# A change to a kernel

A Trainium2 kernel in Tile. Each change is traced through the code before it is run; then its result is given, and at the end why.

## The inputs

From the reference program:

~~~python
D_MODEL = 1024
BATCH = 1
SEQ = 512
DEPTH = 1
PLE_DIM = 256
CONV_WIDTH = 1024
CONV_K = 3
N_HEADS = 4
QK_DIM = 1024
V_DIM = 2048
DK = QK_DIM // N_HEADS
DV = V_DIM // N_HEADS
CHUNK = 64
EPS = 1e-6
SPLIT_SIZES = (CONV_WIDTH, CONV_WIDTH, CONV_WIDTH, CONV_WIDTH,
               QK_DIM, QK_DIM, V_DIM, V_DIM, V_DIM, N_HEADS, N_HEADS,
               D_MODEL, D_MODEL)
N_IN = sum(SPLIT_SIZES)
SPLIT_POINTS = tuple(int(s) for s in np.cumsum(SPLIT_SIZES)[:-1])
kernel_name = "hybrid_shortconv_mlstm_gated_merge"
_drawn_inputs = setup_inputs
def setup_inputs(seed: int = 0) -> dict:
    key = jax.random.key(seed)
    ks = jax.random.split(key, 16)
    nrm = jax.random.normal
    f32 = jnp.float32
    x = nrm(ks[0], (BATCH, SEQ, D_MODEL), f32)
    p = nrm(ks[1], (DEPTH, BATCH, SEQ, PLE_DIM), f32)
    g_mix = 1.0 + 0.02 * nrm(ks[2], (DEPTH, D_MODEL), f32)
    w_in = nrm(ks[3], (DEPTH, D_MODEL, N_IN), f32) * D_MODEL ** -0.5
    conv_w = nrm(ks[4], (DEPTH, CONV_K, CONV_WIDTH), f32) * CONV_K ** -0.5
    conv_b = 0.02 * nrm(ks[5], (DEPTH, CONV_WIDTH), f32)
    w_a_out = nrm(ks[6], (DEPTH, CONV_WIDTH, D_MODEL), f32) * CONV_WIDTH ** -0.5
    gb_noise = 0.1 * nrm(ks[7], (DEPTH, 2 * N_HEADS), f32)
    f_offset = jnp.concatenate([jnp.zeros((N_HEADS,), f32), jnp.linspace(3.0, 6.0, N_HEADS, dtype=f32)])
    b_gates = gb_noise + f_offset
    g_head = 1.0 + 0.02 * nrm(ks[8], (DEPTH, V_DIM), f32)
    w_b_out = nrm(ks[9], (DEPTH, V_DIM, D_MODEL), f32) * V_DIM ** -0.5
    w_o = nrm(ks[10], (DEPTH, D_MODEL, D_MODEL), f32) * D_MODEL ** -0.5
    g_ple = 1.0 + 0.02 * nrm(ks[11], (DEPTH, D_MODEL), f32)
    w_ple_gate = nrm(ks[12], (DEPTH, D_MODEL, D_MODEL), f32) * D_MODEL ** -0.5
    w_ple = nrm(ks[13], (DEPTH, PLE_DIM, D_MODEL), f32) * PLE_DIM ** -0.5
    g_final = 1.0 + 0.02 * nrm(ks[14], (D_MODEL,), f32)
    return {"x": x, "p": p, "g_mix": g_mix, "w_in": w_in, "conv_w": conv_w,
            "conv_b": conv_b, "w_a_out": w_a_out, "b_gates": b_gates,
            "g_head": g_head, "w_b_out": w_b_out, "w_o": w_o, "g_ple": g_ple,
            "w_ple_gate": w_ple_gate, "w_ple": w_ple, "g_final": g_final}
def setup_inputs(seed=0):
    import zlib
    import numpy as np
    out = dict(_drawn_inputs(seed))
    spreads = {}
    factors = {'g_mix': 4.185,
     'conv_b': 44.696,
     'g_head': 64.0,
     'g_ple': 64.0,
     'g_final': 8.251,
     'p': 8.0,
     'w_ple_gate': 8.0,
     'w_ple': 8.0}
    for name, (base, spread) in spreads.items():
        noise = np.random.default_rng([zlib.crc32(name.encode()), seed]).standard_normal(out[name].shape)
        drawn = base * np.exp(spread * noise) if base else spread * noise
        out[name] = __import__('jax').numpy.asarray(drawn.astype(out[name].dtype))
    for name, factor in factors.items():
        out[name] = (out[name] * factor).astype(out[name].dtype)
    return out
~~~

## The kernel

This version passes the check below.

~~~python
from collections import deque
from contextlib import ExitStack
import concourse.bass as bass
import concourse.tile as tile
from concourse import mybir
from concourse.masks import make_identity
from concourse._compat import with_exitstack
F32 = mybir.dt.float32
F32R = mybir.dt.float32r
AF = mybir.ActivationFunctionType
ALU = mybir.AluOpType
P = 128
S = 512
NT = S // P
D = 1024
KT = D // P
PLE = 256
NH = 4
DK = 256
DV = 512
EPS = 1e-6
NEG = -1e30
XA, BA, CA, ZA = 0, 1024, 2048, 3072
Q, K, V, O, ZB = 4096, 5120, 6144, 8192, 10240
IG, GA, GB = 12288, 12296, 13320
HC = 4
HH = HC // 2
CW = 512
NRAW = 4
@with_exitstack
def hybrid_block(ctx, tc, x, p, g_mix, w_in, conv_w, conv_b, w_a_out, b_gates, g_head,
                 w_b_out, w_o, g_ple, w_ple_gate, w_ple, g_final, out):
    nc = tc.nc
    act, dve, pool, pe = nc.scalar, nc.vector, nc.gpsimd, nc.tensor
    ET = mybir.EngineType
    ctx.enter_context(tc.manual_schedule(engines={ET.PE, ET.Activation, ET.DVE, ET.Pool}))
    const = ctx.enter_context(tc.tile_pool(name="const", bufs=1))
    wraw = ctx.enter_context(tc.tile_pool(name="wraw", bufs=NRAW))
    wsplit = ctx.enter_context(tc.tile_pool(name="wsplit", bufs=2))
    ps_mm = ctx.enter_context(tc.tile_pool(name="ps_mm", bufs=4, space=bass.MemoryType.PSUM))
    ps_x = ctx.enter_context(tc.tile_pool(name="ps_x", bufs=4, space=bass.MemoryType.PSUM))
    dram = ctx.enter_context(tc.tile_pool(name="dram", bufs=1, space=bass.MemoryType.DRAM))
    def open_pool(name, bufs=1, **kw):
        c = tc.tile_pool(name=name, bufs=bufs, reuse_waits="tile", **kw)
        return c, c.__enter__()
    def close(*cs):
        for c in cs:
            c.__exit__(None, None, None)
    w_in_v = w_in[0].rearrange("(kt p) n -> p kt n", p=P)
    w_a_v = w_a_out[0].rearrange("(kt p) n -> p kt n", p=P)
    w_b_v = w_b_out[0].rearrange("(kt p) n -> p kt n", p=P)
    w_o_v = w_o[0].rearrange("(kt p) n -> p kt n", p=P)
    w_pg_v = w_ple_gate[0].rearrange("(kt p) n -> p kt n", p=P)
    w_ple_v = w_ple[0].rearrange("(kt p) n -> p kt n", p=P)
    chunks, operands = [], []
    H2 = S // 2
    def chunk(view, k0, pieces):
        got, pos = [], 0
        for c, n in pieces:
            got.append((view[:, k0:k0 + HC, c:c + n], slice(0, HC), slice(pos, pos + n)))
            pos += n
        chunks.append(got)
        return len(chunks) - 1
    def block(view, pieces, halves=(0, HC)):
        for k0 in halves:
            operands.append((chunk(view, k0, pieces), []))
    def pair(view, c1, c2):
        b11, b21, b12, b22 = (chunk(view, k, [(c, CW)]) for c, k in ((c1, 0), (c1, HC), (c2, 0), (c2, HC)))
        operands.extend([(b11, [(b11, b12)]), (b21, [(b12, b22)]), (b11, [(b11, b22)]), (b22, []), (b11, [(b11, b21)]),
                         (b12, []), (b11, [])])
    chunks.append([(w_ple_v[:, k:k + 1, n * CW:(n + 1) * CW], slice(2 * n + k, 2 * n + k + 1), slice(0, CW))
                   for n in range(2) for k in range(2)])
    operands.append((0, []))
    CONV = [[(o + c * P, P) for o in (XA, CA, BA, ZA)] for c in range(KT)]
    block(w_in_v, CONV[0])
    pair(w_in_v, GB, GB + CW)
    for h in range(NH):
        block(w_in_v, [(Q + h * DK, DK), (K + h * DK, DK)])
        pair(w_in_v, V + h * DV, O + h * DV)
        if h % 2 == 0:
            pair(w_in_v, ZB + h * DV, ZB + (h + 1) * DV)
    pair(w_in_v, GA, GA + CW)
    for n in range(2):
        block(w_b_v, [(n * CW, CW)], range(0, 16, HC))
    for c in range(1, KT):
        block(w_in_v, CONV[c])
    for view in (w_a_v, w_o_v, w_pg_v):
        for n in range(2):
            block(view, [(n * CW, CW)])
    last_use = {}
    for i, (r, add) in enumerate(operands):
        last_use[r] = i
        for to, _ in add:
            last_use[to] = i
    state = {"raw": 0, "split": 0, "use": 0}
    raws, splits, pieces, active = {}, {}, deque(), []
    def load_raw(between=None):
        i = state["raw"]
        state["raw"] += 1
        raws[i] = wraw.tile([P, HC, CW], F32, name=f"wraw{i}", tag="wraw")
        for src, ks, cs in chunks[i]:
            nc.sync.dma_start(raws[i][:, ks, cs], src)
            if between:
                between = between()
    def load_free():
        while state["raw"] < len(chunks) and len(raws) < NRAW:
            load_raw()
    def split_tiles(i, h):
        parts = [wsplit.tile([P, HH, CW], F32R, name=f"w{u}{i}{h}", tag=f"w{u}{h}", align_bytes=256)
                 for u in ("hi", "lo")]
        splits.setdefault(i, []).append(parts)
        return raws[operands[i][0]][:, HH * h:HH * h + HH, :], *parts
    def split_half(i, h, e_lo=None):
        t, hi, lo = split_tiles(i, h)
        act.activation(hi, t, AF.Copy)
        (e_lo or dve).tensor_tensor(lo, t, hi.bitcast(F32), ALU.subtract)
        ks = slice(HH * h, HH * h + HH)
        for to, c in operands[i][1]:
            nc.gpsimd.dma_start(raws[to][:, ks, :], chunks[c][0][0][:, ks, :], accum_op=ALU.add)
        if h == 1:
            done(i)
    def done(i):
        for c in [c for c in raws if last_use[c] == i]:
            del raws[c]
        load_free()
    def queue_split():
        i = state["split"]
        if i < len(operands):
            state["split"] = i + 1
            pieces.extend((i, h) for h in range(2))
    def next_operand():
        i = state["use"]
        state["use"] += 1
        while pieces:
            split_half(*pieces.popleft())
        queue_split()
        got = splits.pop(i)
        return [[got[kt // HH][u][:, kt % HH, :] for kt in range(HC)] for u in range(2)]
    def tick():
        if pieces:
            split_half(*pieces.popleft())
        for g in list(active):
            if next(g, True):
                active.remove(g)
    def step(task=None):
        tick()
        if task is not None:
            active.append(task)
    def drain():
        while active:
            tick()
    def tasks(*parts):
        for f in parts:
            if f:
                f()
            yield
    def mm3(ps, a, b, first, last, **kw):
        pe.matmul(ps, lhsT=a[0], rhs=b[0], start=first, stop=False, **kw)
        pe.matmul(ps, lhsT=a[0], rhs=b[1], start=False, stop=False, **kw)
        pe.matmul(ps, lhsT=a[1], rhs=b[0], start=False, stop=last, **kw)
    def cut(hi, lo, src, scale=None):
        if scale is None:
            act.activation(hi, src, AF.Copy)
            dve.tensor_tensor(lo, src, hi.bitcast(F32), ALU.subtract)
        else:
            act.activation(hi, src, AF.Copy, scale=scale)
            dve.scalar_tensor_tensor(lo, src, scale, hi.bitcast(F32), ALU.mult, ALU.subtract)
    def newton(e, a, r):
        dve.tensor_tensor(e, a, r, ALU.mult)
        dve.tensor_tensor(e, e, r, ALU.mult)
        dve.tensor_scalar(e, e, -0.5, 1.5, ALU.mult, ALU.add)
    ident = const.tile([P, P], F32, name="ident")
    make_identity(nc, ident)
    cmask = const.tile([P, P], F32, name="cmask")
    pool.memset(cmask, 0.0)
    pool.affine_select(out=cmask, in_=cmask, compare_op=ALU.is_ge, fill=NEG, base=0,
                       pattern=[[1, P]], channel_multiplier=-1)
    mhalf = const.tile([P, NT], F32, name="mhalf")
    pool.memset(mhalf, -0.5)
    ones = const.tile([P, 1], F32, name="ones")
    dve.memset(ones, 1.0)
    nmr = const.tile([64, S], F32R, name="nmr", align_bytes=256)
    pool.memset(nmr.bitcast(F32), 0.0)
    sel = const.tile([64, NH, P], F32R, name="sel", align_bytes=256)
    pool.memset(sel.bitcast(F32), 0.0)
    ple_d = dram.tile([P, NT, D], F32, name="ple_d")
    yt_d = [[dram.tile([P, 4, S], F32, name=f"yt_d{h}{u}") for u in range(2)] for h in range(NH - 1)]
    ya_d = [dram.tile([P, S], F32, name=f"ya_d{u}") for u in range(2)]
    sg_d = [dram.tile([P, NT, CW], F32, name=f"sg_d{g}") for g in range(4)]
    z_d = {h: dram.tile([P, NT, DV], F32, name=f"z_d{h}") for h in (1, 3)}
    m_d = [dram.tile([P, NT, CW], F32, name=f"m_d{n}") for n in range(2)]
    hn_ctx, hnp = open_pool("hn", side="right")
    hn_hi = hnp.tile([P, KT, S], F32R, name="hn_hi", align_bytes=256)
    hn_lo = hnp.tile([P, KT, S], F32R, name="hn_lo", align_bytes=256)
    hn = (hn_hi, hn_lo)
    hs_ctx, hsp = open_pool("hs", side="right")
    hs = [[hsp.tile([P, HC, H2], F32R, name=f"hs{i}{u}", align_bytes=256) for u in range(2)] for i in range(4)]
    tp_ctx, tp = open_pool("temps")
    def temp(tag, name=None, dt=F32):
        return tp.tile([P, S], dt, name=name or tag, tag=tag, bufs={"c": 3}.get(tag, 2))
    def bank(m):
        return ps_mm.tile([P, S], F32, name="mm", tag=("ma", "mb")[m // 2], bufs=2)
    def block_fm(post=None):
        pss = [None] * 4
        for c in range(2):
            w = next_operand()
            for m in range(4):
                if c == 0:
                    pss[m] = bank(m)
                for kt in range(HC):
                    mm3(pss[m], [u[kt][:, m * P:(m + 1) * P] for u in w], [u[:, c * HC + kt, :] for u in hn],
                        c == 0 and kt == 0, c == 1 and kt == HC - 1)
                step(post(m, pss[m]) if c == 1 else None)
    def block_tm(lhs, post):
        pss = [None] * NT
        for c, (parts, k0) in enumerate(lhs):
            w = next_operand()
            for t in range(NT):
                if c == 0:
                    pss[t] = bank(t)
                for kt in range(HC):
                    mm3(pss[t], [u[:, k0 + kt, t * P:(t + 1) * P] for u in parts], [u[kt] for u in w],
                        c == 0 and kt == 0, c == len(lhs) - 1 and kt == HC - 1)
                step(post(t, pss[t]) if c == len(lhs) - 1 else None)
    def strassen(lhs, sink):
        acc, bb, cc, sn, sv = ([None, None] for _ in range(5))
        def product(j, banks, tag, task):
            w = next_operand()
            for i in range(2):
                if tag:
                    banks[i] = ps_mm.tile([P, CW], F32, name="mm", tag=tag, bufs=2)
                for kt in range(HC):
                    mm3(banks[i], [u[:, kt, i * P:(i + 1) * P] for u in lhs[j]], [u[kt] for u in w],
                        bool(tag) and kt == 0, kt == HC - 1, skip_group_check=not tag)
                step(task(i))
        def snap(to, i, tag, src, scale):
            to[i] = temp(tag)
            act.activation(to[i], src, AF.Copy, scale=scale)
        def out(u, v, op):
            c = temp("c")
            dve.tensor_tensor(c, u, v, op)
            return c
        def t1(i):
            snap(sn, i, "s", acc[i], 1.0)
            yield
        def t2(i):
            yield from sink(0, i, out(sn[i], bb[i], ALU.add))
        def t3(i):
            snap(sv, i, "v", cc[i], 1.0)
            yield
        def t5(i):
            snap(sn, i, "s", acc[i], -1.0)
            yield from sink(1, i, out(sn[i], cc[i], ALU.subtract))
        def t6(i):
            snap(sn, i, "s", acc[i], -1.0)
            yield from sink(1, 2 + i, out(sn[i], sv[i], ALU.subtract))
        product(0, acc, "ma", t1)
        product(1, bb, "mb", t2)
        product(2, cc, "mb", t3)
        product(3, cc, None, lambda i: None)
        product(4, acc, None, t5)
        product(5, acc, None, t6)
        product(6, acc, None, lambda i: sink(0, 2 + i, acc[i]))
    def conv_tasks(c, put):
        w = [cw[:, j * KT + c:j * KT + c + 1] for j in range(3)]
        t = {}
        def xa(ps):
            t["x"] = temp("e", "cx")
            act.activation(t["x"], ps, AF.Copy)
            yield
        def ca(ps):
            u, v = temp("c", "cu"), temp("c", "cv")
            t["v"] = v
            dve.tensor_tensor(u, t["x"], ps, ALU.mult)
            dve.tensor_scalar(v, u, w[2], None, ALU.mult)
            for j in range(2):
                n = S - 2 + j
                dve.scalar_tensor_tensor(v[:, S - n:], u[:, :n], w[j], v[:, S - n:], ALU.mult, ALU.add)
            yield
        def ba(ps):
            dve.scalar_tensor_tensor(t["v"], t["v"], cb[:, c:c + 1], ps, ALU.add, ALU.mult)
            yield
        def za(ps):
            z = temp("e", "cz")
            act.activation(z, ps, AF.Sigmoid)
            dve.tensor_tensor(z, z, ps, ALU.mult)
            pool.tensor_tensor(t["v"], t["v"], z, ALU.mult)
            yield
            put(t["v"])
        return lambda m, ps: (xa, ca, ba, za)[m](ps)
    start_ctx, sp = open_pool("start")
    pin = sp.tile([P, NT, PLE], F32, name="pin", tag="hsf0", align_bytes=256)
    def load_p(k):
        nc.sync.dma_start(pin[:, :, k * P:(k + 1) * P],
                          p[0, 0, :, k * P:(k + 1) * P].rearrange("(t p) c -> p t c", p=P))
    load_p(0)
    load_raw(lambda: load_p(1))
    pT = [sp.tile([P, 2, S], F32R, name=f"pT{i}", tag="pT" if i else "hsf1", align_bytes=256) for i in range(2)]
    wg = sp.tile([P, KT, P], F32R, name="wg", align_bytes=256)
    prow = sp.tile([64, P], F32, name="prow")
    wg_raw = sp.tile([P, KT, 2 * NH], F32, name="wg_raw")
    bg = sp.tile([NH, 2], F32, name="bg")
    ss = sp.tile([P, NT], F32, name="ss")
    tmp = [sp.tile([P, NT], F32, name=f"rtmp{i}") for i in range(3)]
    ples = [temp(u, f"ple{i}") for i, u in enumerate("ssvvccee")]
    xin = sp.tile([P, NT, D], F32, name="xin", tag="xin")
    hnf = sp.tile([P, KT, S], F32, name="hnf")
    sq = hnf[:, 0:2, :].rearrange("p k s -> p (k s)")
    for t in range(NT):
        nc.sync.dma_start(xin[:, t, :], x[0, t * P:(t + 1) * P, :])
    nc.sync.dma_start(prow[0:8, :], g_mix[0].rearrange("(c p) -> c p", p=P))
    nc.sync.dma_start(prow[8:32, :], conv_w[0].rearrange("j (c p) -> (j c) p", p=P))
    nc.sync.dma_start(prow[32:40, :], conv_b[0].rearrange("(c p) -> c p", p=P))
    nc.sync.dma_start(prow[40:56, :], g_head[0].rearrange("(c p) -> c p", p=P))
    nc.sync.dma_start(prow[56:64, :], g_ple[0].rearrange("(c p) -> c p", p=P))
    load_raw()
    nc.sync.dma_start(wg_raw, w_in_v[:, :, IG:IG + 2 * NH])
    nc.sync.dma_start(bg, b_gates[0].rearrange("(g h) -> h g", g=2))
    prm = const.tile([P, 64], F32, name="prm")
    gm = prm[:, 0:8]
    cw = prm[:, 8:32]
    cb = prm[:, 32:40]
    gh = prm[:, 40:56]
    gp = prm[:, 56:64]
    pool.memset(wg.bitcast(F32), 0.0)
    def turn_p(k):
        pt = ps_x.tile([P, S], F32, name="ptp", tag="x")
        for t in range(NT):
            pe.transpose(pt[:, t * P:(t + 1) * P], pin[:, t, k * P:(k + 1) * P], ident)
        return pt
    def square_x(t):
        act.activation(sq, xin[:, t, :], AF.Square, accum_out=ss[:, t:t + 1])
    def power_x(t):
        dve.tensor_scalar(tmp[0][:, t:t + 1], ss[:, t:t + 1], 1.0 / D, EPS, ALU.mult, ALU.add)
        pool.tensor_tensor(tmp[1][:, t:t + 1], tmp[0][:, t:t + 1], mhalf[:, :1], ALU.pow)
    def scale_x(t):
        a, r, e = (u[:, t:t + 1] for u in tmp)
        dve.scalar_tensor_tensor(e, r, a, r, ALU.mult, ALU.mult)
        dve.tensor_scalar(e, e, -0.5, 1.5, ALU.mult, ALU.add)
        dve.tensor_scalar(xin[:, t, :], xin[:, t, :], r, e, ALU.mult, ALU.mult)
    def turn_x(k):
        pt = ps_x.tile([P, S], F32, name="pt", tag="x")
        for t in range(NT):
            pe.transpose(pt[:, t * P:(t + 1) * P], xin[:, t, k * P:(k + 1) * P], ident)
        cut(hn_hi[:, k, :], hn_lo[:, k, :], pt, gm[:, k:k + 1])
        act.activation(hnf[:, k, :], pt, AF.Copy, scale=gm[:, k:k + 1])
    def keep_ple(t, n, ps, on_dve=False):
        u = ples[4 * n + t]
        if on_dve:
            dve.tensor_copy(u, ps)
        else:
            act.activation(u, ps, AF.Copy)
    for h in range(2):
        split_tiles(0, h)
    def split_quarter(q, e_lo):
        hi, lo = (u[:, q % HH, :] for u in splits[0][q // HH])
        raw = raws[0][:, q, :]
        act.activation(hi, raw, AF.Copy)
        e_lo.tensor_tensor(lo, raw, hi.bitcast(F32), ALU.subtract)
    for k in range(2):
        ptp = turn_p(k)
        split_quarter(k, dve)
        cut(pT[0][:, k, :], pT[1][:, k, :], ptp)
    split_quarter(2, pool)
    split_quarter(3, pool)
    state["split"] = 2
    del raws[0]
    for t in range(3):
        square_x(t)
    whi, wlo = ([splits[0][q // HH][u][:, q % HH, :] for q in range(4)] for u in range(2))
    state["use"] = 1
    splits.pop(0)
    def ple_part(ps, n, k, t):
        mm3(ps, [u[:, k, t * P:(t + 1) * P] for u in pT], [whi[2 * n + k], wlo[2 * n + k]], k == 0, k == 1)
    pss = [bank(t) for t in range(NT)]
    for k in range(2):
        for t in range(NT):
            ple_part(pss[t], 0, k, t)
    for t in range(3):
        keep_ple(t, 0, pss[t], True)
        if t < 2:
            power_x(t)
    keep_ple(3, 0, pss[3])
    square_x(3)
    scale_x(0)
    power_x(2)
    scale_x(1)
    power_x(3)
    scale_x(2)
    scale_x(3)
    pss = [bank(t) for t in range(NT)]
    for k, t in [(0, 0), (0, 1), (0, 2), (0, 3), (1, 0), (1, 1), (1, 2)]:
        ple_part(pss[t], 1, k, t)
    pt = ps_x.tile([P, S], F32, name="pt", tag="x")
    pe.transpose(pt[:, :64], prow, ident[:64, :64])
    dve.tensor_copy(prm, pt[:, :64])
    for t in range(2):
        keep_ple(t, 1, pss[t])
    split_half(1, 0, pool)
    for k in range(3):
        turn_x(k)
    ple_part(pss[3], 1, 1, 3)
    for t in range(2, NT):
        keep_ple(t, 1, pss[t])
    turn_x(3)
    split_half(1, 1, pool)
    for n in range(2):
        for t in range(NT):
            nc.sync.dma_start(ple_d[:, t, n * CW:(n + 1) * CW], ples[4 * n + t])
    load_free()
    pss = [bank(m) for m in range(4)]
    state["use"] = 2
    state["split"] = 3
    w = splits.pop(1)
    for h in range(2):
        for m in range(4):
            for kt in range(HH):
                mm3(pss[m], [u[:, kt, m * P:(m + 1) * P] for u in w[h]], [u[:, h * HH + kt, :] for u in hn],
                    h == 0 and kt == 0, False)
            if h == 0:
                turn_x(HC + m)
            elif m % 2:
                split_half(2, m // 2)
    for g in range(2):
        src = wg_raw[:, :, g * NH:(g + 1) * NH]
        dve.tensor_copy(wg[:, :, 32 * g:32 * g + NH], src)
        dve.tensor_tensor(wg[:, :, 64 + 32 * g:64 + 32 * g + NH], src,
                          wg[:, :, 32 * g:32 * g + NH].bitcast(F32), ALU.subtract)
    for r in (0, 32):
        dve.tensor_copy(sel[r:r + NH], ident[r:r + NH, r:r + NH].unsqueeze(2).broadcast_to([NH, NH, P]))
    psg = ps_x.tile([P, S], F32, name="psg", tag="x")
    for k in range(KT):
        pe.matmul(psg, lhsT=wg[:, k, :], rhs=hn_hi[:, k, :], start=k == 0, stop=False)
        pe.matmul(psg, lhsT=wg[:, k, :], rhs=hn_lo[:, k, :], start=False, stop=k == KT - 1)
    a11, a12 = (hnf[:, c * HC:(c + 1) * HC, :H2] for c in range(2))
    a21, a22 = (hnf[:, c * HC:(c + 1) * HC, H2:] for c in range(2))
    hsf = [sp.tile([P, HC, H2], F32, name=f"hsf{i}", tag=f"hsf{i}", align_bytes=256) for i in range(2)]
    def left(i, dst, u, v, op, scale=1.0):
        pool.tensor_tensor(dst, u, v, op)
        yield
        act.activation(hs[i][0], dst, AF.Copy, scale=scale)
        dve.scalar_tensor_tensor(hs[i][1], dst, scale, hs[i][0].bitcast(F32), ALU.mult, ALU.subtract)
    left_sums = [(0, hsf[0], a22, a21, ALU.subtract), (1, hsf[1], hsf[0], a11, ALU.add, -1.0),
                 (3, a12, hsf[1], a12, ALU.subtract), (2, a21, a11, a21, ALU.subtract)]
    hq = [[u[:, c * HC:(c + 1) * HC, v * H2:(v + 1) * H2] for u in hn] for c, v in ((0, 0), (1, 0), (1, 1))]
    hn_lhs = [hq[0], hq[1], hs[0], hs[3], hs[1], hs[2], hq[2]]
    def keep_ya(v):
        hi, lo = (temp("s", f"ya{u}", F32R) for u in range(2))
        cut(hi, lo, v)
        for i, u in enumerate((hi, lo)):
            nc.gpsimd.dma_start(ya_d[i], u.bitcast(F32))
    post = conv_tasks(0, keep_ya)
    w = next_operand()
    for m in range(4):
        for kt in range(HC):
            mm3(pss[m], [u[kt][:, m * P:(m + 1) * P] for u in w], [u[:, HC + kt, :] for u in hn],
                False, kt == HC - 1)
        step(post(m, pss[m]))
        active.append(left(*left_sums[m]))
        next(active[-1])
    rows = sp.tile([NH, 8, S], F32, name="rows", tag="xin")
    li, lf, la, u1, off, bcf, ul0f, mxf = (rows[:, i, :] for i in range(8))
    bc, ul0, mx, lfv = (u.rearrange("h (t l) -> h t l", l=P) for u in (bcf, ul0f, mxf, lf))
    PAIR = {(j, t): t * (t + 1) // 2 + j for t in range(NT) for j in range(t + 1)}
    ul = rows[:, 2:5, :].rearrange("h a b -> h (a b)").rearrange("h (n s) -> h n s", s=P)
    negm, mrow = li, lf
    carry = const.tile([NH, NT], F32, name="carry")
    def gate_rows():
        for g, dst in enumerate((li, lf)):
            act.activation(dst, psg[64 + 32 * g:64 + 32 * g + NH, :], AF.Identity, bias=bg[:, g:g + 1])
            dve.tensor_tensor(dst, dst, psg[32 * g:32 * g + NH, :], ALU.add)
        yield
        act.activation(la, lf, AF.Abs)
        act.activation(la, la, AF.Exp, scale=-1.0)
        yield
        dve.tensor_scalar(u1, la, 1.0, None, ALU.add)
        dve.scalar_tensor_tensor(off, u1, 1.0, la, ALU.subtract, ALU.subtract)
        act.activation(la, u1, AF.Ln)
        yield
        dve.scalar_tensor_tensor(lf, lf, 0.0, off, ALU.min, ALU.add)
        dve.tensor_tensor(lf, lf, la, ALU.subtract)
        yield
        for t in range(NT):
            dve.tensor_tensor_scan(bc[:, t, :], ones[:NH].broadcast_to([NH, P]), lfv[:, t, :], 0.0, ALU.mult, ALU.add)
        yield
        dve.tensor_tensor(ul0f, li, bcf, ALU.subtract)
        dve.tensor_copy(ul[:, 0, :], ul0[:, 0, :])
        yield
        for t in range(1, NT):
            tot = bc[:, t - 1, P - 1:P]
            n0, n1 = PAIR[(0, t - 1)], PAIR[(0, t)]
            dve.tensor_scalar(ul[:, n1:n1 + t, :], ul[:, n0:n0 + t, :], tot, None, ALU.add)
            dve.tensor_copy(ul[:, n1 + t, :], ul0[:, t, :])
            if t == 2:
                yield
        for t in range(NT):
            if t == 0:
                init = -3.0e38
            else:
                dve.tensor_tensor(carry[:, t:t + 1], mx[:, t - 1, P - 1:P], bc[:, t - 1, P - 1:P], ALU.add)
                init = carry[:, t:t + 1]
            dve.tensor_tensor_scan(mx[:, t, :], ul0[:, t, :], ul0[:, t, :], init, ALU.max, ALU.max)
            if t % 2:
                yield
        dve.tensor_scalar(negm, mxf, -1.0, None, ALU.mult)
        dve.tensor_copy(nmr[0:NH], negm)
        yield
        dve.tensor_tensor(nmr[32:32 + NH], negm, nmr[0:NH].bitcast(F32), ALU.subtract)
        dve.tensor_tensor(mrow, negm, bcf, ALU.subtract)
        yield
        ptc = ps_x.tile([P, S], F32, name="ptc", tag="x")
        for n in PAIR.values():
            pe.transpose(ptc[:, 4 * n:4 * n + 4], ul[:, n, :], ident[:NH, :NH])
        for t in range(NT):
            pe.transpose(ptc[:, 40 + 4 * t:44 + 4 * t], mrow[:, t * P:(t + 1) * P], ident[:NH, :NH])
        yield
        dve.tensor_copy(colsb, ptc[:, :56])
        act.activation(enm.rearrange("p t h -> p (t h)"), colsb[:, 40:], AF.Exp)
    colsb = const.tile([P, 56], F32, name="colsb")
    enm = const.tile([P, NT, NH], F32, name="enm")
    def sink_gate(g):
        def sink(n, t, src):
            sg = temp("e", "sg")
            act.activation(sg, src, AF.Sigmoid)
            nc.gpsimd.dma_start(sg_d[g + n][:, t, :], sg)
            yield
        return sink
    active.append(gate_rows())
    strassen(hn_lhs, sink_gate(0))
    drain()
    close(start_ctx)
    POFF = [0, 512, 896, 1152]
    T0 = [0, 128, 256, 384]
    def ptile(u, j, t):
        a = POFF[j] + (t - j) * P
        return u[:, a:a + P]
    def turn(h, y, to=None):
        yt = to or [hp.tile([P, 4, S], F32R, name=f"yc{u}", tag=f"vv{u}", align_bytes=256) for u in range(2)]
        pts = {}
        for i in range(3):
            for v in range(2 * i - 2, 2 * i) if i else ():
                cut(*[u[:, v, :] for u in yt], pts[v], gh[:, 4 * h + v:4 * h + v + 1])
            for v in range(2 * i, 2 * i + 2) if i < 2 else ():
                pts[v] = ps_x.tile([P, S], F32, name="pty", tag="x")
                for t in range(NT):
                    pe.transpose(pts[v][:, t * P:(t + 1) * P], y[:, t, v * P:(v + 1) * P], ident)
            if i < 2:
                yield
        if not to:
            for u in range(2):
                nc.gpsimd.dma_start(yt_d[h][u], yt[u].bitcast(F32))
    def scores(h, qk, pr, pp):
        pnb = ps_x.tile([P, S], F32, name="pnb", tag="x")
        pe.matmul(pnb, lhsT=sel[:, h, :], rhs=nmr, start=True, stop=True)
        yield
        negb = hq2.tile([P, S], F32, name="negb")
        act.activation(negb, pnb, AF.Copy)
        negd = hq2.tile([P, NT, P], F32, name="negd")
        dve.tensor_tensor(negd, negb.rearrange("p (t l) -> p t l", l=P),
                          cmask.unsqueeze(1).broadcast_to([P, NT, P]), ALU.add)
        sc, e = {}, {}
        for k in range(NT + 3):
            if k < NT:
                t0 = min(T0[k], 256)
                sc[k] = ps_x.tile([P, S], F32, name="sc", tag="x")
                for d in range(2):
                    mm3(sc[k][:, t0:S], [u[:, 2 + d, k * P:(k + 1) * P] for u in qk],
                        [u[:, d, t0:S] for u in qk], d == 0, d == 1)
                e[k] = temp("e")
                for t in range(k, NT):
                    c = 4 * PAIR[(k, t)] + h
                    src = negd[:, t, :] if t == k else negb[:, t * P:(t + 1) * P]
                    act.activation(e[k][:, t * P:(t + 1) * P], src, AF.Exp, bias=colsb[:, c:c + 1])
            if 0 <= k - 1 < NT:
                j = k - 1
                sl = slice(POFF[j], POFF[j] + S - T0[j])
                dve.scalar_tensor_tensor(pp[:, sl], sc[j][:, T0[j]:], DK ** -0.5, e[j][:, T0[j]:], ALU.mult, ALU.mult)
                act.activation(pr[0][:, sl], pp[:, sl], AF.Copy)
            if 0 <= k - 2 < NT:
                j = k - 2
                sl = slice(POFF[j], POFF[j] + S - T0[j])
                dve.tensor_tensor(pr[1][:, sl], pp[:, sl], pr[0][:, sl].bitcast(F32), ALU.subtract)
            if 1 <= k - 3 + 0 < NT:
                j = k - 3
                sl = slice(POFF[j], POFF[j] + S - T0[j])
                pool.tensor_tensor(pp[:, T0[j]:S], pp[:, T0[j]:S], pp[:, sl], ALU.add)
            yield
    def head(h):
        qk, vv = [], []
        def cut_qk(m, ps):
            if not qk:
                qk.extend(hp.tile([P, 4, S], F32R, name=f"qk{i}", align_bytes=256) for i in range(2))
            cut(qk[0][:, m, :], qk[1][:, m, :], ps)
            yield
        block_fm(cut_qk)
        pr = [hq2.tile([P, 1280], F32R, name=f"pr{i}", align_bytes=256) for i in range(2)]
        pp = hq2.tile([P, 1280], F32, name="pp")
        gt = []
        def sink_vo(n, t, src):
            if n == 0:
                if not vv:
                    vv.extend(hp.tile([P, NT, DV], F32R, name=f"vv{i}", align_bytes=256) for i in range(2))
                act.activation(vv[0][:, t, :], src, AF.Copy)
                if t < 2:
                    yield
                dve.tensor_tensor(vv[1][:, t, :], src, vv[0][:, t, :].bitcast(F32), ALU.subtract)
            elif h % 2:
                so = temp("e", "so")
                act.activation(so, src, AF.Sigmoid)
                pool.tensor_tensor(gt[0][:, t, :], gt[0][:, t, :], so, ALU.mult)
            else:
                act.activation(gt[0][:, t, :], src, AF.Sigmoid)
            yield
        def begin():
            yield from scores(h, qk, pr, pp)
            gt.append(hp.tile([P, NT, DV], F32, name="gt", tag="qk0", align_bytes=256))
            if h % 2:
                nc.gpsimd.dma_start(gt[0], z_d[h])
        active.append(begin())
        strassen(hn_lhs, sink_vo)
        gt = gt[0]
        den, dabs, inv, hss, hr, *htmp = (cols[:, i, :] for i in range(8))
        y = hp.tile([P, NT, DV], F32, name="y", tag="qk1", align_bytes=256)
        def denominators(psd):
            dve.tensor_copy(den, psd[:, :NT])
            dve.scalar_tensor_tensor(dabs, den, -1.0, den, ALU.mult, ALU.max)
            dve.tensor_tensor(dabs, dabs, enm[:, :, h], ALU.max)
            dve.reciprocal(inv, dabs)
            yield
        def weighted_sum(t, ps):
            dve.tensor_scalar(y[:, t, :], ps, inv[:, t:t + 1], None, ALU.mult)
            junk = temp("e", "junk")
            act.activation(junk, y[:, t, :], AF.Square, accum_out=hss[:, t:t + 1])
            yield
        late = []
        for t in range(NT):
            ps = ps_x.tile([P, S], F32, name="pv", tag="x")
            for j in range(t + 1):
                mm3(ps, [ptile(u, j, t) for u in pr], [u[:, j, :] for u in vv], j == 0, j == t)
            if t == 1:
                psd = ps_x.tile([P, S], F32, name="psd", tag="x")
                for i in range(NT):
                    pe.matmul(psd[:, i:i + 1], lhsT=pp[:, i * P:(i + 1) * P], rhs=ones, start=True, stop=True)
            late.append(weighted_sum(t, ps))
            step()
            if t == 1:
                active.append(denominators(psd))
            if t >= 1:
                active.extend(late)
                late = []
        def norm(t):
            dve.scalar_tensor_tensor(y[:, t, :], y[:, t, :], hr[:, t:t + 1], gt[:, t, :], ALU.mult, ALU.mult)
        def rsqrt():
            a, r, e = htmp
            dve.tensor_scalar(a, hss, 1.0 / DV, EPS, ALU.mult, ALU.add)
            pool.tensor_tensor(r, a, mhalf, ALU.pow)
            yield
            newton(e, a, r)
            dve.tensor_tensor(hr, r, e, ALU.mult)
            for t in range(NT) if h % 2 else ():
                norm(t)
                if t == 1:
                    yield
        def sink_z(n, t, src):
            sz = temp("e", "sz")
            act.activation(sz, src, AF.Sigmoid)
            dve.tensor_tensor(sz, sz, src, ALU.mult)
            if n == 0:
                pool.tensor_tensor(gt[:, t, :], gt[:, t, :], sz, ALU.mult)
                yield
                norm(t)
            else:
                nc.gpsimd.dma_start(z_d[h + 1][:, t, :], sz)
            yield
        active.append(rsqrt())
        if h % 2 == 0:
            strassen(hn_lhs, sink_z)
        return y
    def finish(h, y, wait, to=None):
        for _ in range(wait):
            yield
        yield from turn(h, y, to)
    hp_ctx, hp = open_pool("heads")
    hq_ctx, hq2 = open_pool("scores")
    cols = hq2.tile([P, 8, NT], F32, name="cols")
    for h in range(NH):
        y = head(h)
        if h < NH - 1:
            active.append(finish(h, y, 2 + h % 2))
    yts = [[hp.tile([P, 4, S], F32R, name=f"yt0{u}", tag=f"vv{u}", align_bytes=256) for u in range(2)]]
    def load_yt(hh):
        for u in range(2):
            nc.sync.dma_start(yts[hh][u].bitcast(F32), yt_d[hh][u])
    load_yt(0)
    strassen(hn_lhs, sink_gate(2))
    drain()
    close(hq_ctx, hs_ctx)
    wb_ctx, wbp = open_pool("wb")
    for hh in range(1, NH):
        yts.append([wbp.tile([P, 4, S], F32R, name=f"yt{hh}{u}", align_bytes=256) for u in range(2)])
    load_yt(1)
    load_yt(2)
    active.append(finish(NH - 1, y, 0, yts[3]))
    def gate_heads(n):
        sgs = [temp(u, "sgb") for u in "ssvv"]
        for t in range(NT):
            nc.sync.dma_start(sgs[t], sg_d[n][:, t, :])
        def post(t, ps):
            mt = temp("c", "mt")
            dve.tensor_tensor(mt, sgs[t], ps, ALU.mult)
            nc.gpsimd.dma_start(m_d[n][:, t, :], mt)
            yield
        return post
    for n in range(2):
        block_tm([(yts[hh], 0) for hh in range(NH)], gate_heads(n))
    drain()
    close(wb_ctx, hp_ctx)
    mp_ctx, mp = open_pool("merge")
    m = mp.tile([P, NT, D], F32, name="m", tag="m")
    cv_ctx, cvp = open_pool("conv")
    ya = [cvp.tile([P, KT, S], F32R, name=f"ya{i}", align_bytes=256) for i in range(2)]
    for i in range(2):
        nc.sync.dma_start(ya[i][:, 0, :].bitcast(F32), ya_d[i])
    def put_ya(c):
        def put(v):
            act.activation(ya[0][:, c, :], v, AF.Copy)
            pool.tensor_tensor(ya[1][:, c, :], v, ya[0][:, c, :].bitcast(F32), ALU.subtract)
        return put
    for c in range(1, KT):
        block_fm(conv_tasks(c, put_ya(c)))
    drain()
    close(hn_ctx)
    mg_ctx, mgp = open_pool("merged", side="right")
    mg = [mgp.tile([P, KT, S], F32R, name=f"mg{i}", align_bytes=256) for i in range(2)]
    def turn_to(dst, src, n, scale=None):
        ks = range(n * HC, (n + 1) * HC)
        yield
        pts = {}
        for i in range(3):
            if i > 0:
                for k in ks[2 * i - 2:2 * i]:
                    cut(dst[0][:, k, :], dst[1][:, k, :], pts[k], scale[:, k:k + 1] if scale is not None else None)
            for k in ks[2 * i:2 * i + 2]:
                pts[k] = ps_x.tile([P, S], F32, name="ptk", tag="x")
                for t in range(NT):
                    pe.transpose(pts[k][:, t * P:(t + 1) * P], src[:, t, k * P:(k + 1) * P], ident)
            yield
    def gate_conv(n):
        sga = [temp(u, "sga") for u in "ssvv"]
        for t in range(NT):
            nc.sync.dma_start(sga[t], sg_d[2 + n][:, t, :])
            nc.sync.dma_start(m[:, t, n * CW:(n + 1) * CW], m_d[n][:, t, :])
        def post(t, ps):
            mc = m[:, t, n * CW:(n + 1) * CW]
            dve.tensor_tensor(sga[t], sga[t], ps, ALU.mult)
            dve.tensor_tensor(mc, mc, sga[t], ALU.add)
            yield
        return post
    for n in range(2):
        block_tm([(ya, 0), (ya, HC)], gate_conv(n))
        active.append(turn_to(mg, m, n))
    close(cv_ctx)
    ep_ctx, ep = open_pool("end")
    h2 = [ep.tile([P, KT, S], F32R, name=f"h2_{i}", align_bytes=256) for i in range(2)]
    xr = mp.tile([P, NT, D], F32, name="xr")
    for t in range(NT):
        nc.gpsimd.dma_start(xr[:, t, :], x[0, t * P:(t + 1) * P, :])
    gfin = ep.tile([P, D], F32, name="gfin")
    nc.gpsimd.dma_start(gfin, g_final.partition_broadcast(P))
    ple = ep.tile([P, NT, D], F32, name="ple")
    nc.gpsimd.dma_start(ple, ple_d)
    ess = ep.tile([P, NT, 2], F32, name="ess")
    etot = ep.tile([P, NT], F32, name="etot")
    er = ep.tile([P, NT], F32, name="er")
    etmp = [ep.tile([P, NT], F32, name=f"etmp{i}") for i in range(3)]
    half = [slice(0, CW), slice(CW, D)]
    def add_residual(n):
        def post(t, ps):
            sl = xr[:, t, half[n]]
            dve.tensor_tensor(sl, sl, ps, ALU.add)
            sq = temp("c", "esq")
            act.activation(sq, sl, AF.Square, accum_out=ess[:, t, n:n + 1])
            yield
        return post
    for n in range(2):
        block_tm([(mg, 0), (mg, HC)], add_residual(n))
        active.append(turn_to(h2, xr, n, gp))
    def norm_scale():
        yield
        a, r, e = etmp
        dve.tensor_tensor(etot, ess[:, :, 0], ess[:, :, 1], ALU.add)
        dve.tensor_scalar(a, etot, 1.0 / D, EPS, ALU.mult, ALU.add)
        pool.tensor_tensor(r, a, mhalf, ALU.pow)
        yield
        newton(e, a, r)
        dve.tensor_tensor(er, r, e, ALU.mult)
    active.append(norm_scale())
    fss = ep.tile([P, NT, 4], F32, name="fss")
    xg = mp.tile([P, NT, D], F32, name="xg", tag="m")
    def gated(ps, t, c, i):
        sl = xr[:, t, c]
        g, sq = (temp(u)[:, :c.stop - c.start] for u in "ec")
        act.activation(g, ps, AF.Sigmoid, scale=er[:, t:t + 1])
        dve.tensor_tensor(g, g, ple[:, t, c], ALU.mult)
        dve.tensor_tensor(sl, sl, g, ALU.add)
        act.activation(sq, sl, AF.Square, accum_out=fss[:, t, i:i + 1])
    def gate_embedding(t, ps):
        gated(ps, t, half[0], 0)
        yield
    block_tm([(h2, 0), (h2, HC)], gate_embedding)
    drain()
    base = ep.tile([P, NT], F32, name="base")
    dve.tensor_scalar(base, fss[:, :, 0], 1.0 / D, EPS, ALU.mult, ALU.add)
    wl = []
    def last_part(t, cs, a, b, ps):
        for c in cs:
            if c == len(wl):
                wl.append(next_operand())
            for kt in range(HC):
                mm3(ps[:, :b - a], [u[:, c * HC + kt, t * P:(t + 1) * P] for u in h2],
                    [u[kt][:, a:b] for u in wl[c]], c == 0 and kt == 0, c == 1 and kt == HC - 1)
            tick()
    def power(t, i):
        a, r, _ = (u[:, t:t + 1] for u in etmp)
        dve.tensor_scalar(a, fss[:, t, i:i + 1], 1.0 / D, base[:, t:t + 1], ALU.mult, ALU.add)
        pool.tensor_tensor(r, a, mhalf[:, :1], ALU.pow)
    def final(t):
        a, r, e = (u[:, t:t + 1] for u in etmp)
        dve.scalar_tensor_tensor(e, r, a, r, ALU.mult, ALU.mult)
        dve.tensor_scalar(e, e, -0.5, 1.5, ALU.mult, ALU.add)
        for n in range(2):
            y = temp("sv"[n], "y")
            dve.tensor_scalar(y, xg[:, t, half[n]], r, e, ALU.mult, ALU.mult)
            nc.sync.dma_start(out[0, t * P:(t + 1) * P, half[n]], y)
    def weighted(t, c):
        pool.tensor_tensor(xg[:, t, c], xr[:, t, c], gfin[:, c], ALU.mult)
    pss = [bank(t) for t in range(NT)]
    for t in range(2):
        last_part(t, [0], 0, CW, pss[t])
    for t in range(3):
        last_part(t, [1] if t < 2 else [0, 1], 0, CW, pss[t])
    psl = ps_x.tile([P, S], F32, name="mml", tag="x")
    last_part(3, [0, 1], 0, CW // 2, pss[3])
    last_part(3, [0, 1], CW // 2, CW, psl)
    for t in range(NT):
        weighted(t, half[0])
    q = [slice(CW, CW + CW // 2), slice(CW + CW // 2, D)]
    gated(pss[0], 0, half[1], 1)
    power(0, 1)
    weighted(0, half[1])
    gated(pss[1], 1, half[1], 1)
    final(0)
    power(1, 1)
    weighted(1, half[1])
    final(1)
    gated(pss[2], 2, half[1], 1)
    power(2, 1)
    weighted(2, half[1])
    gated(pss[3][:, :CW // 2], 3, q[0], 1)
    weighted(3, q[0])
    final(2)
    gated(psl[:, :CW // 2], 3, q[1], 2)
    dve.tensor_scalar(base[:, 3:4], fss[:, 3, 1:2], 1.0 / D, base[:, 3:4], ALU.mult, ALU.add)
    weighted(3, q[1])
    power(3, 2)
    final(3)
    close(ep_ctx, mp_ctx, tp_ctx, mg_ctx)
_INS = ["x", "p", "g_mix", "w_in", "conv_w", "conv_b", "w_a_out", "b_gates", "g_head",
        "w_b_out", "w_o", "g_ple", "w_ple_gate", "w_ple", "g_final"]
def kernel(**inputs):
    import numpy as np
    import concourse.bacc as bacc
    from concourse.bass_utils import run_bass_kernel_spmd as run
    nc = bacc.Bacc("TRN2", target_bir_lowering=False, num_devices=1)
    arrays, args = {}, []
    for name in _INS:
        a = np.ascontiguousarray(inputs[name])
        arrays[f"in_{name}"] = a
        args.append(nc.dram_tensor(f"in_{name}", a.shape, mybir.dt.from_np(a.dtype), kind="ExternalInput").ap())
    args.append(nc.dram_tensor("out_0", (1, S, D), F32, kind="ExternalOutput").ap())
    with tile.TileContext(nc) as tc:
        hybrid_block(tc, *args)
    r = run(nc, [arrays], core_ids=[0])
    return r.results[0]["out_0"]
~~~

## The check

Each version is built for the chip and then run in the instruction-level simulator with its race detector on. The run must end, and the outputs must be finite and agree with the reference within bounds. A version can fail by a data race, a semaphore race, a deadlock, NaN or inf, wrong values, a read of memory that it has not written, or a refusal by the build. The simulator fills memory that was never written with NaN and refuses most reads of bytes that still belong to an earlier tile. Tile gives a tile its slot at its first write; tiles of one tag take their slots in the order in which the code first writes them, while other ready work may be reordered; a deadlock over slots is found when the kernel is built.

## Change 1, to the kernel above

~~~diff
--- before.py
+++ after.py
@@ -93,7 +93,7 @@
         for to, _ in add:
             last_use[to] = i
     state = {"raw": 0, "split": 0, "use": 0}
-    raws, splits, pieces, active = {}, {}, deque(), []
+    raws, splits, pieces, active, fresh = {}, {}, deque(), [], []
     def load_raw(between=None):
         i = state["raw"]
         state["raw"] += 1
@@ -137,23 +137,17 @@
         got = splits.pop(i)
         return [[got[kt // HH][u][:, kt % HH, :] for kt in range(HC)] for u in range(2)]
     def tick():
+        new = [g for g in fresh if not next(g, True)]
+        fresh.clear()
         if pieces:
             split_half(*pieces.popleft())
-        for g in list(active):
-            if next(g, True):
-                active.remove(g)
-    def step(task=None):
+        active[:] = [g for g in active if not next(g, True)] + new
+    def step(*some):
         tick()
-        if task is not None:
-            active.append(task)
+        fresh.extend(g for g in some if g is not None)
     def drain():
-        while active:
+        while active or fresh:
             tick()
-    def tasks(*parts):
-        for f in parts:
-            if f:
-                f()
-            yield
     def mm3(ps, a, b, first, last, **kw):
         pe.matmul(ps, lhsT=a[0], rhs=b[0], start=first, stop=False, **kw)
         pe.matmul(ps, lhsT=a[0], rhs=b[1], start=False, stop=False, **kw)
@@ -198,8 +192,9 @@
     tp_ctx, tp = open_pool("temps")
     def temp(tag, name=None, dt=F32):
         return tp.tile([P, S], dt, name=name or tag, tag=tag, bufs={"c": 3}.get(tag, 2))
-    def bank(m):
-        return ps_mm.tile([P, S], F32, name="mm", tag=("ma", "mb")[m // 2], bufs=2)
+    order = ["ma", "mb"]
+    def bank(m, tag=None):
+        return ps_mm.tile([P, S], F32, name="mm", tag=tag or order[m // 2], bufs=2)
     def block_fm(post=None):
         pss = [None] * 4
         for c in range(2):
@@ -228,7 +223,7 @@
             w = next_operand()
             for i in range(2):
                 if tag:
-                    banks[i] = ps_mm.tile([P, CW], F32, name="mm", tag=tag, bufs=2)
+                    banks[i] = bank(i, tag)
                 for kt in range(HC):
                     mm3(banks[i], [u[:, kt, i * P:(i + 1) * P] for u in lhs[j]], [u[kt] for u in w],
                         bool(tag) and kt == 0, kt == HC - 1, skip_group_check=not tag)
@@ -244,23 +239,31 @@
             snap(sn, i, "s", acc[i], 1.0)
             yield
         def t2(i):
-            yield from sink(0, i, out(sn[i], bb[i], ALU.add))
+            c = out(sn[i], bb[i], ALU.add)
+            yield
+            yield from sink(0, i, c)
         def t3(i):
             snap(sv, i, "v", cc[i], 1.0)
             yield
         def t5(i):
             snap(sn, i, "s", acc[i], -1.0)
-            yield from sink(1, i, out(sn[i], cc[i], ALU.subtract))
+            c = out(sn[i], cc[i], ALU.subtract)
+            yield
+            yield from sink(1, i, c)
         def t6(i):
             snap(sn, i, "s", acc[i], -1.0)
-            yield from sink(1, 2 + i, out(sn[i], sv[i], ALU.subtract))
-        product(0, acc, "ma", t1)
-        product(1, bb, "mb", t2)
-        product(2, cc, "mb", t3)
+            c = out(sn[i], sv[i], ALU.subtract)
+            yield
+            yield from sink(1, 2 + i, c)
+        a, b = order
+        product(0, acc, a, t1)
+        product(1, bb, b, t2)
+        product(2, cc, b, t3)
         product(3, cc, None, lambda i: None)
         product(4, acc, None, t5)
         product(5, acc, None, t6)
         product(6, acc, None, lambda i: sink(0, 2 + i, acc[i]))
+        order.reverse()
     def conv_tasks(c, put):
         w = [cw[:, j * KT + c:j * KT + c + 1] for j in range(3)]
         t = {}
@@ -343,7 +346,7 @@
         for t in range(NT):
             pe.transpose(pt[:, t * P:(t + 1) * P], xin[:, t, k * P:(k + 1) * P], ident)
         cut(hn_hi[:, k, :], hn_lo[:, k, :], pt, gm[:, k:k + 1])
-        act.activation(hnf[:, k, :], pt, AF.Copy, scale=gm[:, k:k + 1])
+        pool.tensor_tensor(hnf[:, k, :], hn_hi[:, k, :].bitcast(F32), hn_lo[:, k, :].bitcast(F32), ALU.add)
     def keep_ple(t, n, ps, on_dve=False):
         u = ples[4 * n + t]
         if on_dve:
@@ -421,27 +424,18 @@
                 turn_x(HC + m)
             elif m % 2:
                 split_half(2, m // 2)
-    for g in range(2):
-        src = wg_raw[:, :, g * NH:(g + 1) * NH]
-        dve.tensor_copy(wg[:, :, 32 * g:32 * g + NH], src)
-        dve.tensor_tensor(wg[:, :, 64 + 32 * g:64 + 32 * g + NH], src,
-                          wg[:, :, 32 * g:32 * g + NH].bitcast(F32), ALU.subtract)
-    for r in (0, 32):
-        dve.tensor_copy(sel[r:r + NH], ident[r:r + NH, r:r + NH].unsqueeze(2).broadcast_to([NH, NH, P]))
-    psg = ps_x.tile([P, S], F32, name="psg", tag="x")
-    for k in range(KT):
-        pe.matmul(psg, lhsT=wg[:, k, :], rhs=hn_hi[:, k, :], start=k == 0, stop=False)
-        pe.matmul(psg, lhsT=wg[:, k, :], rhs=hn_lo[:, k, :], start=False, stop=k == KT - 1)
     a11, a12 = (hnf[:, c * HC:(c + 1) * HC, :H2] for c in range(2))
     a21, a22 = (hnf[:, c * HC:(c + 1) * HC, H2:] for c in range(2))
     hsf = [sp.tile([P, HC, H2], F32, name=f"hsf{i}", tag=f"hsf{i}", align_bytes=256) for i in range(2)]
-    def left(i, dst, u, v, op, scale=1.0):
-        pool.tensor_tensor(dst, u, v, op)
-        yield
-        act.activation(hs[i][0], dst, AF.Copy, scale=scale)
-        dve.scalar_tensor_tensor(hs[i][1], dst, scale, hs[i][0].bitcast(F32), ALU.mult, ALU.subtract)
-    left_sums = [(0, hsf[0], a22, a21, ALU.subtract), (1, hsf[1], hsf[0], a11, ALU.add, -1.0),
-                 (3, a12, hsf[1], a12, ALU.subtract), (2, a21, a11, a21, ALU.subtract)]
+    pool.tensor_tensor(hsf[0], a22, a21, ALU.subtract)
+    pool.tensor_tensor(hsf[1], hsf[0], a11, ALU.add)
+    pool.tensor_tensor(a12, hsf[1], a12, ALU.subtract)
+    pool.tensor_tensor(a21, a11, a21, ALU.subtract)
+    def left():
+        for i, src, scale in ((0, hsf[0], 1.0), (3, a12, 1.0), (1, hsf[1], -1.0), (2, a21, 1.0)):
+            act.activation(hs[i][0], src, AF.Copy, scale=scale)
+            dve.scalar_tensor_tensor(hs[i][1], src, scale, hs[i][0].bitcast(F32), ALU.mult, ALU.subtract)
+            yield
     hq = [[u[:, c * HC:(c + 1) * HC, v * H2:(v + 1) * H2] for u in hn] for c, v in ((0, 0), (1, 0), (1, 1))]
     hn_lhs = [hq[0], hq[1], hs[0], hs[3], hs[1], hs[2], hq[2]]
     def keep_ya(v):
@@ -456,8 +450,17 @@
             mm3(pss[m], [u[kt][:, m * P:(m + 1) * P] for u in w], [u[:, HC + kt, :] for u in hn],
                 False, kt == HC - 1)
         step(post(m, pss[m]))
-        active.append(left(*left_sums[m]))
-        next(active[-1])
+    for g in range(2):
+        src = wg_raw[:, :, g * NH:(g + 1) * NH]
+        dve.tensor_copy(wg[:, :, 32 * g:32 * g + NH], src)
+        dve.tensor_tensor(wg[:, :, 64 + 32 * g:64 + 32 * g + NH], src,
+                          wg[:, :, 32 * g:32 * g + NH].bitcast(F32), ALU.subtract)
+    for r in (0, 32):
+        dve.tensor_copy(sel[r:r + NH], ident[r:r + NH, r:r + NH].unsqueeze(2).broadcast_to([NH, NH, P]))
+    psg = ps_x.tile([P, S], F32, name="psg", tag="x")
+    for k in range(KT):
+        pe.matmul(psg, lhsT=wg[:, k, :], rhs=hn_hi[:, k, :], start=k == 0, stop=False)
+        pe.matmul(psg, lhsT=wg[:, k, :], rhs=hn_lo[:, k, :], start=False, stop=k == KT - 1)
     rows = sp.tile([NH, 8, S], F32, name="rows", tag="xin")
     li, lf, la, u1, off, bcf, ul0f, mxf = (rows[:, i, :] for i in range(8))
     bc, ul0, mx, lfv = (u.rearrange("h (t l) -> h t l", l=P) for u in (bcf, ul0f, mxf, lf))
@@ -468,6 +471,8 @@
     def gate_rows():
         for g, dst in enumerate((li, lf)):
             act.activation(dst, psg[64 + 32 * g:64 + 32 * g + NH, :], AF.Identity, bias=bg[:, g:g + 1])
+        yield
+        for g, dst in enumerate((li, lf)):
             dve.tensor_tensor(dst, dst, psg[32 * g:32 * g + NH, :], ALU.add)
         yield
         act.activation(la, lf, AF.Abs)
@@ -475,6 +480,7 @@
         yield
         dve.tensor_scalar(u1, la, 1.0, None, ALU.add)
         dve.scalar_tensor_tensor(off, u1, 1.0, la, ALU.subtract, ALU.subtract)
+        yield
         act.activation(la, u1, AF.Ln)
         yield
         dve.scalar_tensor_tensor(lf, lf, 0.0, off, ALU.min, ALU.add)
@@ -520,12 +526,12 @@
     enm = const.tile([P, NT, NH], F32, name="enm")
     def sink_gate(g):
         def sink(n, t, src):
-            sg = temp("e", "sg")
+            sg = temp("e", "sg") if n == 0 and t > 1 else src
             act.activation(sg, src, AF.Sigmoid)
             nc.gpsimd.dma_start(sg_d[g + n][:, t, :], sg)
             yield
         return sink
-    active.append(gate_rows())
+    active.extend((left(), gate_rows()))
     strassen(hn_lhs, sink_gate(0))
     drain()
     close(start_ctx)
@@ -642,11 +648,10 @@
                 for i in range(NT):
                     pe.matmul(psd[:, i:i + 1], lhsT=pp[:, i * P:(i + 1) * P], rhs=ones, start=True, stop=True)
             late.append(weighted_sum(t, ps))
-            step()
-            if t == 1:
-                active.append(denominators(psd))
-            if t >= 1:
-                active.extend(late)
+            if t == 0:
+                step()
+            else:
+                step(*([denominators(psd)] if t == 1 else []), *late)
                 late = []
         def norm(t):
             dve.scalar_tensor_tensor(y[:, t, :], y[:, t, :], hr[:, t:t + 1], gt[:, t, :], ALU.mult, ALU.mult)
~~~

### Trace

1. The diff, in order.
- `fresh` list: `tick` runs new tasks first, then `pieces`, then `active`; new tasks are appended after `active`. `step` fills `fresh`, `drain` watches both lists, and `tasks` goes.
- `bank(m, tag)` takes its tag from `order`; `strassen` uses `a, b = order` and reverses it at its end (PSUM tags `ma`, `mb`, two slots each).
- `t2`, `t5`, `t6`: a yield between `out` (tag `c`) and the sink.
- `turn_x`: `hnf[:, k, :]` becomes a Pool add of `hn_hi` and `hn_lo`.
- The `wg`, `sel` and `psg` block moves below the conv block. Pool sums are issued at once, and `left()` is one task with four steps.
- `gate_rows`: two more yields.
- `sink_gate`: `sg` is in place on `src` unless `n == 0 and t > 1`.
- `head`: `denominators` and `late` go through `step`.

2. Pool add in `turn_x`. Both inputs and the output are SBUF, so the rule against Pool touching PSUM is respected. `cut` writes `hn_hi[:, k, :]` on Activation and `hn_lo[:, k, :]` on DVE just before, over the same bytes. The earlier user of `hnf[:, 0:2]` is the `sq` scratch, a tracked write after write. The sum restores the scaled value up to the rounding of `lo`, which the products already carry. Closed.

3. Left sums. Pool computes `hsf[0] = a22-a21`, `hsf[1] = hsf[0]+a11`, `a12 = hsf[1]-a12`, `a21 = a11-a21`, the old values in the old order. `left()` casts 0, 3, 1, 2. Number the ticks of a `strassen` T1 to T14, two per product. `left` is in `active`, so it writes `hs[0]` at T1, `hs[3]` at T2, `hs[1]` at T3 and `hs[2]` at T4. Product 2 is issued after T4 and reads `hs[0]`; products 3, 4 and 5 read `hs[3]`, `hs[1]` and `hs[2]`. Every write precedes its read.

4. PSUM in `strassen`. `t3(0)` runs at T6, and product 3 adds onto `cc[0]` after T6. `t5(0)` runs at T10, before product 5 adds onto `acc[0]`; `t5(1)` at T11, before `acc[1]` is touched again. `t6(0)` at T12 and `t6(1)` at T13 precede product 6 in the same way. After the reversal the next block starts on the tag of `bb` and `cc`, last read at T11, while `sink(0, 3, acc[1])` reads the other tag at the next T1. The banks are ordered.

5. In-place `sg`. For `n == 1`, and for `n == 0` with `t < 2`, `src` is the SBUF tile `c` from `out`; for `n == 0`, `t` 2 and 3, it is PSUM `acc`, and a `temp("e")` is used. No DMA reads PSUM, which the Trainium skill's PSUM page forbids. Tag `c` has three slots: at T11 and T12 `t5(0)`, `t5(1)` and `t6(0)` hold three; at T13 the fourth comes from `t6(1)`, after the sink of `t5(0)` at T11. That sink's Activation and DMA are already issued, so the slot can come free.

6. Does the new order of tasks break a value? `rsqrt` is put in `active` while weighted sum 3 is in `fresh`; at the next tick `fresh` runs first, so `hss[:, 3]` is written before it is read. `begin` creates `gt` at T9, and the first `n == 1` sink runs at T11. For `turn_to`, the last `post` runs at tick 1 and the transposes start at tick 2. These values hold.

7. Does the new order break a slot order? A new task now runs ahead of older active tasks. The place to test is where a new task and an old one allocate the same tag in the same tick. Tag `s` has `bufs={"c": 3}.get(tag, 2)`, that is 2. Its users near the start are `keep_ya` (`temp("s", f"ya{u}", F32R)`, twice) and `snap(sn, i, "s", acc[i], 1.0)`.

8. Ticks by hand around the first `strassen`.
- The last pass of the conv loop, `step(post(3, pss[3]))`, leaves `fresh = [za]`. Then `active` receives `left` and `gate_rows`.
- T1, in `product(0)` with i=0: `za` runs its first part (Sigmoid, multiply, Pool multiply) and yields. `active` becomes `left, gate_rows, za`, and `fresh = [t1(0)]`.
- T2, i=1: `new = [g for g in fresh if not next(g, True)]` runs `t1(0)` first. Its `snap` makes and writes `sn[0]`, tag `s`. After that `active` runs: `left`, `gate_rows`, then `za` resumes at `put(t["v"])`, which is `keep_ya`, making `hi` and `lo`, tag `s`.
- T3: `t1(1)` writes `sn[1]`. T4: `t2(0)` reads `sn[0]`.

The first writes on tag `s` are therefore `sn[0]`, `hi`, `lo`, `sn[1]`.

9. Slots. The `ples` tiles that used tag `s` were stored by DMAs issued well before, so both slots come free. `sn[0]` takes one and `hi` takes the other. `lo` is written by `dve.tensor_tensor(lo, src, hi.bitcast(F32), ALU.subtract)`. That instruction reads `hi` itself, so the slot of `hi` cannot be given back before it; the DMA of `hi` reads it too. Only the slot of `sn[0]` is left. Its last reader is `out(sn[0], bb[0], ALU.add)` in `t2(0)`, a `dve.tensor_tensor` issued two ticks later, at T4.

10. Can that reader go first? The kernel opens `tc.manual_schedule(engines={ET.PE, ET.Activation, ET.DVE, ET.Pool})`, which names DVE, so DVE takes its instructions in the order of the code, and the VectorE queue is strict FIFO per the Trainium skill's PSUM page. The write of `lo` at T2 stands ahead of the add at T4 on DVE and waits for that add. This is a cycle on one engine, independent of timing.

11. Does the old order have the cycle? There `za` was in `active` ahead of `left` and `gate_rows`, and `t1(0)` was appended at the end, so at T2 `keep_ya` came first: `hi`, `lo`, then `sn[0]`, waiting only for a DMA already issued. The reordering alone produces the cycle.

12. Remaining: the moved `psg` block reads `wg`, memset early by Pool, and `wg_raw`, loaded earlier. `psg` is used by `gate_rows` from T1, with the adds at T2 after both bias activations. `sel` is first read in `scores`, much later. No fault there.

13. Weighing. Values, banks and operands trace clean. The cycle over the two slots of tag `s` (`sn[0]`, `hi`, `lo`) is certain wherever DVE keeps program order, and slot deadlocks are found when the kernel is built, before any value is computed. The forecast is a deadlock. The remaining doubt is whether the schedule could let the T4 add pass the waiting write.

Verdict before the run: it deadlocks (chance of passing: 5 in 100).

### Result

The version deadlocked.

~~~text
DeadlockException: Deadlock detected!
Tile ya1_601 (needed by I-603, InstTensorTensor from kernel.py::158) is waiting for a slot of tag 's' of pool 'temps' (bufs=2); all of that tag's slots are held by s_586, ya0_600.
Tile wraw8_695 (needed by I-696, InstDMACopy from kernel.py::102) is waiting for a slot of tag 'wraw' of pool 'wraw' (bufs=4); all of that tag's slots are held by wraw3_339, wraw5_343, wraw6_445, wraw7_593.
If the tiles on a line above must be live at the same time, raise bufs= for their tag or give some of them another tag.
  line 886, in kernel: with tile.TileContext(nc) as tc:
~~~

## Trying a fix

Steps 8 to 10 found it: `s_586` is `sn[0]`, `ya0_600` is `hi`, and `ya1_601` is `lo`, whose subtraction I-603 waits on tag `s`. The `wraw8_695` line likely follows from that stop. Running `keep_ya` before `t1(0)` is one cure; one tick after the conv loop supplies this.

~~~diff
--- before.py
+++ after.py
@@ -451,4 +451,5 @@
                 False, kt == HC - 1)
         step(post(m, pss[m]))
+    tick()
     for g in range(2):
         src = wg_raw[:, :, g * NH:(g + 1) * NH]
~~~

The added tick runs the first part of `za`, so T1 runs `keep_ya` and T2 runs `t1(0)`. Tag `s` is then written as `hi`, `lo`, `sn[0]`, `sn[1]`, and each later tile waits only on a DMA already in the code. The two split pieces were popped at m = 0 and 1, so the tick takes none. Tags `e`, `c` and `v` recount clean; a hidden second fault is the remaining risk. Chance of passing: 88 in 100.

The patched version passed the check.

The passing run confirms that the deadlock was the only fault the check met; no version ran on a chip. The patch cures the fault and keeps the change, but moves the first part of `za` ahead of the `wg`, `sel` and `psg` block, giving up that freedom of order. The forecast's "each later tile waits only on a DMA already in the code" is false: `sn[0]` also waits for the DVE subtraction that reads `hi`, issued earlier. No other place needs mending.

## Why change 1 failed

The deciding rule comes from the section "The check" and the code: a slot is given at a tile's first write, and `tc.manual_schedule` keeps DVE in its printed order. A tile therefore must not wait for a slot that only a later instruction of the same engine can free.

In the earlier kernel `za` stood ahead of `t1(0)` in `active`, so `hi` and `lo` were written before `sn[0]`, and all of their readers came ahead of it.

On a chip. The build stops while the instructions are being ordered, so no program exists and nothing reaches a chip.

The trace in hindsight. The forecast was right, by the true cause. Steps 8 to 10 decided it. Step 5 is false in "at T11 and T12 `t5(0)`, `t5(1)` and `t6(0)` hold three": those tiles are made at T10, T11 and T12, so the three coexist from T12; its conclusion stands. Step 11 is false in "waiting only for a DMA already issued": `sn[0]` would also wait for the DVE subtraction that reads `hi`, likewise issued earlier. The doubt in step 13, whether the T4 add could pass the waiting write, is settled: it could not. The trace did not foresee the second line of the message, about tag `wraw`. The patched version passed once `keep_ya` ran before `t1(0)`, which bears out the order of first writes as the cause.

To carry over. When a change reorders generator tasks that share a tag, list the tag's first writes in the new order, and check that each tile that must wait can get a slot whose remaining readers and writers do not themselves wait for that tile's first write, whether behind it on the same in-order engine or through another engine. One such slot is enough.
